# A block of PE matmul timing sweeps appended after the final output scaling, on reused SBUF and PSUM

A Trainium2 kernel in Tile, reviewed for correctness before it was run.

## The reference

~~~python
import jax, jax.numpy as jnp
from jax import lax
import numpy as np
D_MODEL = 2048
BATCH = 1
SEQ = 256
DEPTH = 1
DEC_BATCH = 8
DEC_SEQ = 1
PAST_LEN = 2048
PAGE_SIZE = 128
POOL_WIDTH = D_MODEL // 4
POOL_WINDOWS = (2, 4, 8, 16)
POOL_GROUPS = len(POOL_WINDOWS)
POOL_GROUP_DIM = POOL_WIDTH // POOL_GROUPS
POOL_BUF = max(POOL_WINDOWS) - 1
LRU_WIDTH = D_MODEL // 2
LRU_BLOCKS = 8
LRU_BLOCK_DIM = LRU_WIDTH // LRU_BLOCKS
LRU_CONV = 4
LRU_C = 8.0
CONF_WIDTH = D_MODEL // 4
CONF_CONV = 31
D_FF = 4 * D_MODEL
N_BRANCH = 3
IN_COLS = POOL_WIDTH + 2 * LRU_WIDTH + 2 * CONF_WIDTH
EPS = 1e-6
kernel_name = "hybrid_pool_rglru_conformer_step"
def rms_norm(x, g):
    xf = x.astype(jnp.float32)
    y = xf * lax.rsqrt(jnp.mean(xf * xf, axis=-1, keepdims=True) + EPS)
    return (y * g.astype(jnp.float32)).astype(x.dtype)
def layer_norm(x, g, b):
    xf = x.astype(jnp.float32)
    mu = jnp.mean(xf, axis=-1, keepdims=True)
    var = jnp.mean(jnp.square(xf - mu), axis=-1, keepdims=True)
    y = (xf - mu) * lax.rsqrt(var + EPS)
    return (y * g.astype(jnp.float32) + b.astype(jnp.float32)).astype(x.dtype)
def causal_dwconv(buf, x, w, b):
    ext = jnp.concatenate([buf.astype(x.dtype), x], axis=1)
    out = lax.conv_general_dilated(
        ext, w[:, None, :].astype(x.dtype), window_strides=(1,), padding='VALID',
        dimension_numbers=('NWC', 'WIO', 'NWC'), feature_group_count=x.shape[-1])
    k1 = w.shape[0] - 1
    return out + b.astype(x.dtype), ext[:, ext.shape[1] - k1:]
def pool_mixer(u, buf, start_pos, w_grp, scale):
    B, T, P = u.shape
    ext = jnp.concatenate([buf.astype(u.dtype), u], axis=1)
    cs = jnp.cumsum(ext.astype(jnp.float32), axis=1)
    cs = jnp.concatenate([jnp.zeros((B, 1, P), jnp.float32), cs], axis=1)
    end = cs[:, POOL_BUF + 1:POOL_BUF + 1 + T]
    pos = (start_pos + jnp.arange(T)).astype(jnp.float32)
    pooled = []
    for gi, w in enumerate(POOL_WINDOWS):
        sl = slice(gi * POOL_GROUP_DIM, (gi + 1) * POOL_GROUP_DIM)
        s = end[:, :, sl] - cs[:, POOL_BUF + 1 - w:POOL_BUF + 1 - w + T, sl]
        cnt = jnp.minimum(jnp.float32(w), pos + 1.0)
        pooled.append(s / cnt[None, :, None])
    d = jnp.concatenate(pooled, axis=-1) - u.astype(jnp.float32)
    d = d.astype(u.dtype).reshape(B, T, POOL_GROUPS, POOL_GROUP_DIM)
    y = jnp.einsum('btgc,gcd->btgd', d, w_grp).reshape(B, T, P) * scale
    return y, ext[:, ext.shape[1] - POOL_BUF:]
def rg_lru(x, h0, start_pos, w_a, b_a, w_x, b_x, lam):
    B, T, R = x.shape
    xb = x.reshape(B, T, LRU_BLOCKS, LRU_BLOCK_DIM)
    gate_r = jax.nn.sigmoid((jnp.einsum('btnc,ncd->btnd', xb, w_a).reshape(B, T, R) + b_a).astype(jnp.float32))
    gate_i = jax.nn.sigmoid((jnp.einsum('btnc,ncd->btnd', xb, w_x).reshape(B, T, R) + b_x).astype(jnp.float32))
    log_a = -LRU_C * gate_r * jax.nn.softplus(-lam.astype(jnp.float32))
    reset = ((start_pos + jnp.arange(T)) == 0)[None, :, None]
    a = jnp.where(reset, 0.0, jnp.exp(log_a))
    mult = jnp.where(reset, 1.0, jnp.sqrt(-jnp.expm1(2.0 * log_a)))
    bterm = x.astype(jnp.float32) * gate_i * mult
    bterm = bterm.at[:, 0].add(a[:, 0] * h0.astype(jnp.float32))
    def combine(l, r):
        return (l[0] * r[0], r[0] * l[1] + r[1])
    _, h = lax.associative_scan(combine, (a, bterm), axis=1)
    return h, h[:, -1]
def hybrid_layer(x, pool_buf, lru_buf, lru_h, conf_buf, start_pos, W):
    (g_mix, w_in, w_pool_grp, pool_scale, w_pool_br, w_lru_conv, b_lru_conv,
     w_lru_a, b_lru_a, w_lru_x, b_lru_x, lru_lambda, w_lru_br, w_conf_conv,
     b_conf_conv, g_conf, b_conf, w_conf_br, w_gate, b_gate, w_out, g_mlp,
     w_up, w_down) = W
    xn = rms_norm(x, g_mix)
    z = xn @ w_in
    c0 = POOL_WIDTH
    c1 = c0 + LRU_WIDTH
    c2 = c1 + LRU_WIDTH
    c3 = c2 + CONF_WIDTH
    u_pool, u_lru, u_gel, c_a, c_b = z[..., :c0], z[..., c0:c1], z[..., c1:c2], z[..., c2:c3], z[..., c3:]
    y_pool, new_pool = pool_mixer(u_pool, pool_buf, start_pos, w_pool_grp, pool_scale)
    y_pool = y_pool @ w_pool_br
    xc, new_lru_buf = causal_dwconv(lru_buf, u_lru, w_lru_conv, b_lru_conv)
    h, h_last = rg_lru(xc, lru_h, start_pos, w_lru_a, b_lru_a, w_lru_x, b_lru_x, lru_lambda)
    y_lru = (h.astype(x.dtype) * jax.nn.gelu(u_gel, approximate=True)) @ w_lru_br
    v = c_a * jax.nn.sigmoid(c_b)
    vc, new_conf = causal_dwconv(conf_buf, v, w_conf_conv, b_conf_conv)
    y_conf = jax.nn.silu(layer_norm(vc, g_conf, b_conf)) @ w_conf_br
    gates = jax.nn.sigmoid(xn @ w_gate + b_gate)
    g_a, g_b, g_c = jnp.split(gates, N_BRANCH, axis=-1)
    x = x + (g_a * y_pool + g_b * y_lru + g_c * y_conf) @ w_out
    hid = jnp.square(jax.nn.relu(rms_norm(x, g_mlp) @ w_up))
    x = x + hid @ w_down
    return x, new_pool, new_lru_buf, h_last.astype(x.dtype), new_conf
def setup_inputs(seed: int = 0) -> dict:
    key = jax.random.key(seed)
    ks = jax.random.split(key, 40)
    f32 = jnp.float32
    def nrm(k, shape, scale):
        return jax.random.normal(k, shape, f32) * scale
    D, L = D_MODEL, DEPTH
    p = 1.0 / (1.0 + 0.0)
    a0 = jax.random.uniform(ks[0], (L, LRU_WIDTH), f32, 0.9, 0.999)
    s = a0 ** (1.0 / LRU_C)
    lru_lambda = jnp.log(s) - jnp.log1p(-s)
    return {
        "x_prompt": nrm(ks[1], (BATCH, SEQ, D), 1.0),
        "x_sample": nrm(ks[2], (DEC_BATCH, DEC_SEQ, D), 1.0),
        "state_pool": nrm(ks[3], (L, DEC_BATCH, POOL_BUF, POOL_WIDTH), 1.0),
        "state_lru_conv": nrm(ks[4], (L, DEC_BATCH, LRU_CONV - 1, LRU_WIDTH), 1.0),
        "state_lru_h": nrm(ks[5], (L, DEC_BATCH, LRU_WIDTH), 0.5),
        "state_conf_conv": nrm(ks[6], (L, DEC_BATCH, CONF_CONV - 1, CONF_WIDTH), 1.0),
        "g_mix": 1.0 + nrm(ks[7], (L, D), 0.05),
        "w_in": nrm(ks[8], (L, D, IN_COLS), D ** -0.5),
        "w_pool_grp": nrm(ks[9], (L, POOL_GROUPS, POOL_GROUP_DIM, POOL_GROUP_DIM), POOL_GROUP_DIM ** -0.5),
        "pool_scale": 1.0 + nrm(ks[10], (L, POOL_WIDTH), 0.1),
        "w_pool_br": nrm(ks[11], (L, POOL_WIDTH, D), POOL_WIDTH ** -0.5),
        "w_lru_conv": nrm(ks[12], (L, LRU_CONV, LRU_WIDTH), LRU_CONV ** -0.5),
        "b_lru_conv": nrm(ks[13], (L, LRU_WIDTH), 0.02),
        "w_lru_a": nrm(ks[14], (L, LRU_BLOCKS, LRU_BLOCK_DIM, LRU_BLOCK_DIM), LRU_BLOCK_DIM ** -0.5),
        "b_lru_a": nrm(ks[15], (L, LRU_WIDTH), 0.02),
        "w_lru_x": nrm(ks[16], (L, LRU_BLOCKS, LRU_BLOCK_DIM, LRU_BLOCK_DIM), LRU_BLOCK_DIM ** -0.5),
        "b_lru_x": nrm(ks[17], (L, LRU_WIDTH), 0.02),
        "lru_lambda": lru_lambda,
        "w_lru_br": nrm(ks[18], (L, LRU_WIDTH, D), LRU_WIDTH ** -0.5),
        "w_conf_conv": nrm(ks[19], (L, CONF_CONV, CONF_WIDTH), CONF_CONV ** -0.5),
        "b_conf_conv": nrm(ks[20], (L, CONF_WIDTH), 0.02),
        "g_conf": 1.0 + nrm(ks[21], (L, CONF_WIDTH), 0.05),
        "b_conf": nrm(ks[22], (L, CONF_WIDTH), 0.02),
        "w_conf_br": nrm(ks[23], (L, CONF_WIDTH, D), CONF_WIDTH ** -0.5),
        "w_gate": nrm(ks[24], (L, D, N_BRANCH * D), D ** -0.5),
        "b_gate": nrm(ks[25], (L, N_BRANCH * D), 0.02),
        "w_out": nrm(ks[26], (L, D, D), D ** -0.5),
        "g_mlp": 1.0 + nrm(ks[27], (L, D), 0.05),
        "w_up": nrm(ks[28], (L, D, D_FF), D ** -0.5),
        "w_down": nrm(ks[29], (L, D_FF, D), 0.5 * D_FF ** -0.5),
        "g_final": 1.0 + nrm(ks[30], (D,), 0.05),
    }
def reference(x_prompt, x_sample, state_pool, state_lru_conv, state_lru_h, state_conf_conv,
              g_mix, w_in, w_pool_grp, pool_scale, w_pool_br, w_lru_conv, b_lru_conv,
              w_lru_a, b_lru_a, w_lru_x, b_lru_x, lru_lambda, w_lru_br, w_conf_conv,
              b_conf_conv, g_conf, b_conf, w_conf_br, w_gate, b_gate, w_out, g_mlp,
              w_up, w_down, g_final):
    Bp = x_prompt.shape[0]
    dt = x_prompt.dtype
    xp, xs = x_prompt, x_sample
    pool_p, lconv_p, lh_p, cconv_p = [], [], [], []
    pool_s, lconv_s, lh_s, cconv_s = [], [], [], []
    for l in range(DEPTH):
        W = (g_mix[l], w_in[l], w_pool_grp[l], pool_scale[l], w_pool_br[l], w_lru_conv[l],
             b_lru_conv[l], w_lru_a[l], b_lru_a[l], w_lru_x[l], b_lru_x[l], lru_lambda[l],
             w_lru_br[l], w_conf_conv[l], b_conf_conv[l], g_conf[l], b_conf[l], w_conf_br[l],
             w_gate[l], b_gate[l], w_out[l], g_mlp[l], w_up[l], w_down[l])
        xp, a1, a2, a3, a4 = hybrid_layer(
            xp,
            jnp.zeros((Bp, POOL_BUF, POOL_WIDTH), dt),
            jnp.zeros((Bp, LRU_CONV - 1, LRU_WIDTH), dt),
            jnp.zeros((Bp, LRU_WIDTH), dt),
            jnp.zeros((Bp, CONF_CONV - 1, CONF_WIDTH), dt),
            0, W)
        pool_p.append(a1); lconv_p.append(a2); lh_p.append(a3); cconv_p.append(a4)
        xs, b1, b2, b3, b4 = hybrid_layer(
            xs, state_pool[l], state_lru_conv[l], state_lru_h[l], state_conf_conv[l],
            PAST_LEN, W)
        pool_s.append(b1); lconv_s.append(b2); lh_s.append(b3); cconv_s.append(b4)
    y_prompt = rms_norm(xp, g_final)
    y_sample = rms_norm(xs, g_final)
    return (y_prompt, y_sample,
            jnp.stack(pool_p), jnp.stack(lconv_p), jnp.stack(lh_p), jnp.stack(cconv_p),
            jnp.stack(pool_s), jnp.stack(lconv_s), jnp.stack(lh_s), jnp.stack(cconv_s))
_drawn_inputs = setup_inputs
def setup_inputs(seed=0):
    import zlib
    import numpy as np
    out = dict(_drawn_inputs(seed))
    spreads = {}
    factors = {'b_lru_a': 8.0,
     'b_lru_x': 7.645,
     'b_conf_conv': 4.512,
     'g_conf': 3.502,
     'b_conf': 8.0,
     'b_gate': 8.0,
     'g_mlp': 2.914}
    for name, (base, spread) in spreads.items():
        noise = np.random.default_rng([zlib.crc32(name.encode()), seed]).standard_normal(out[name].shape)
        drawn = base * np.exp(spread * noise) if base else spread * noise
        out[name] = __import__('jax').numpy.asarray(drawn.astype(out[name].dtype))
    for name, factor in factors.items():
        out[name] = (out[name] * factor).astype(out[name].dtype)
    return out
~~~

## The kernel before

This version passed the check below.

Parts that the change does not touch are left out, as marked.

~~~python
from contextlib import ExitStack
import numpy as np
import concourse.bass as bass
import concourse.tile as tile
from concourse import mybir
from concourse._compat import with_exitstack
F32 = mybir.dt.float32
F32R = mybir.dt.float32r
AF = mybir.ActivationFunctionType
ALU = mybir.AluOpType
AX = mybir.AxisListType
P = 128
D = 2048
TP = 256
TS = 8
N = TP + TS
KD = D // P
EPS = 1e-6
LN_EXP = "natural_log_exp_and_others"
ROOT = "abs_reciprocal_sqrt_and_small"
GELU_C = 1.5957691216057308
GELU_K = 0.044715
_PARAMS = [("pool_scale", 4), ("w_lru_conv", 32), ("b_lru_conv", 8), ("b_lru_a", 8),
# ... lines 24 to 29 left out
NPAR = _at
TAIL = 376
S_SMALL = 4 * TAIL
S_LC, S_H = S_SMALL, S_SMALL + 256
S_IN = 1824
O_POOL, O_LC, O_CC, O_H = 1824, 1884, 1908, 2028
S_OUT = 2036
PITCH = 640
SKEW = 56
HEAD = N + 512
FIRST = 8
CH = 1024
NRAW = 6
NHI = 4
LRU_AT = ((4, 1), (4, 3), (4, 5), (4, 6))
WARM = 17
LEAD = 4
SINGLE = 16
AHEAD = 3
def first_at(c):
    return KD + c * (2 * N + CH)
def weight_plan():
    groups = [("w_in", 0, 16, m) for m in (1, 2, 0, 3, 4, 6, 5)]
# ... lines 53 to 71 left out
def hybrid_step(ctx: ExitStack, tc: tile.TileContext, first, par_in, st_in, wall, y_out, st_out):
    nc = tc.nc
    cpool = ctx.enter_context(tc.tile_pool(name="cpool", bufs=1))
    psum = ctx.enter_context(tc.tile_pool(name="psum", bufs=8, space=bass.MemoryType.PSUM))
# ... lines 76 to 78 left out
    raw = cpool.tile([P, NRAW, CH], F32, name="raw")
    whi = cpool.tile([P, NHI, CH], F32R, name="whi")
    wlo = cpool.tile([P, NHI, CH], F32R, name="wlo")
    par = cpool.tile([P, NPAR], F32, name="par")
    rstd = cpool.tile([P, N], F32, name="rstd")
    a_all = cpool.tile([P, KD * PITCH], F32R, name="A")
    b_all = [cpool.tile([P, 4 * PITCH], F32, name=f"tmp{i}", tag=f"B{i}") for i in range(4)]
    qtmp = cpool.tile([P, 8 * PITCH], F32, name="qtmp", tag="Q")
    L = cpool.tile([P, 8 * PITCH], F32R, name="L", tag="L")
    X = cpool.tile([P, KD, N], F32, name="X")
    B = [b[:, :8 * N].rearrange("p (a n) -> p a n", a=8) for b in b_all]
    G = cpool.tile([P, 24, N], F32, name="G")
    st = cpool.tile([P, S_OUT - S_SMALL], F32, name="st")
    ones = cpool.tile([P, P], F32, name="ones")
    ones_r = cpool.tile([P, P], F32R, name="ones_r")
    eps = cpool.tile([P, 1], F32, name="eps")
    sp = cpool.tile([P, 16], F32, name="sp")
    gfin = cpool.tile([P, KD], F32, name="gfin")
    def pv(name, i=None, n=1):
        a, b = PCOL[name]
        return par[:, a:b] if i is None else par[:, a + i:a + i + n]
    def part(t, k, a, n):
        at = k * PITCH + SKEW + a
        return t[:, at:at + n]
    def low(t, k):
# ... lines 104 to 108 left out
    def two_of(t, k, a):
        return t[:, k * PITCH:(k + 2) * PITCH].rearrange("p (k c) -> p k c", k=2)[:, :, SKEW + a:SKEW + a + N]
    def lows(t, k):
        return two_of(t, k, 0)
    def highs(t, k):
        return two_of(t, k, N)
    def A(k):
        return high(a_all, k) if k < KD else low(a_all, k - KD)
    def acc():
        return psum.tile([P, 512], F32, name="acc", tag="acc")
    def tokens(ps):
        return ps[:, TS:TS + N]
    side, joined = cpool.tile([P, 4, TS], F32, name="side"), []
    def join(ps, by_act):
        t = side[:, len(joined) % 4, :]
        joined.append(t)
        if by_act:
            nc.scalar.copy(t, ps[:, :TS])
        else:
            nc.vector.tensor_copy(t, ps[:, :TS])
        nc.vector.tensor_tensor(ps[:, N:N + TS], ps[:, N:N + TS], t, op=ALU.add)
    spare = nc.const_aps.tensor(1.0, [P, 2 * P], dtype=mybir.dt.bfloat16)
    Gf = G.rearrange("p a n -> p (a n)")
    pext = qtmp[:, 2900:2900 + 4 * (15 + TP)].rearrange("p (g n) -> p g n", g=4)
# ... lines 133 to 136 left out
    def dma_pair(p):
# ... lines 138 to 140 left out
        if 2 * p >= SINGLE and chunks[2 * p][3] == chunks[2 * p + 1][3] == CH:
            nc.sync.dma_start(raw[:, s:s + 2, :], wall[p - FIRST // 2].rearrange("p (a c) -> p a c", a=2))
        else:
            for h in range(2):
                if chunks[2 * p + h][3]:
                    dma_part(2 * p + h, 0, chunks[2 * p + h][3])
    def dma_part(c, a, b):
        src = wall[c // 2 - FIRST // 2, :, c % 2 * CH:] if c >= FIRST else first[:, first_at(c) + 2 * N:]
        nc.sync.dma_start(raw[:, c % NRAW, a:b], src[:, a:b])
    head = [b_all[i] for i in (1, 2)]
    gm = head[0]
    def head_at(k):
        return (KD if k < 2 else 0) + k % 2 * HEAD
    def head_x(k):
        return head[k // 2][:, head_at(k):head_at(k) + N]
    def head_w(k):
        return head[k // 2][:, head_at(k) + N:head_at(k) + HEAD]
    def dma_head(k):
        a, b = head_at(k) * (k > 0), head_at(k) + HEAD
        at = KD * (k > 1) + k // 2 * 2 * HEAD
        nc.sync.dma_start(head[k // 2][:, a:b], first[:, at + a:at + b])
    def dma_x(c):
        at = first_at(c)
        nc.sync.dma_start(X[:, 2 * c:2 * c + 2, :], first[:, at:at + 2 * N].rearrange("p (k n) -> p k n", n=N))
    def split(j, half=None):
        if j >= len(chunks) or not chunks[j][3]:
            return
        r, h, lo = raw[:, j % NRAW, :], whi[:, j % NHI, :], wlo[:, j % NHI, :]
        s = slice(0, chunks[j][3])
        if half is not None:
            s = slice(half * 512, half * 512 + 512)
        nc.scalar.copy(h[:, s], r[:, s])
        nc.vector.tensor_tensor(lo[:, s], r[:, s], f(h[:, s]), op=ALU.subtract)
    def head_half(k, h):
        s = slice(k % 2 * 512 + h * 256, k % 2 * 512 + h * 256 + 256)
        return whi[:, k // 2, s], wlo[:, k // 2, s], head_w(k)[:, h * 256:h * 256 + 256]
    def cast_head(k, h):
        hi, _, w = head_half(k, h)
# ... lines 179 to 182 left out
    ALIKE = (False, N, 2 * N), (True, N, 2 * N), (False, 0, N)
    MIXED = (False, TP, 2 * N), (True, N, 2 * N), (False, 0, TP)
    TURNED = MIXED[1], MIXED[0], MIXED[2]
    def turned(gi, c, kt, m):
        return groups[gi][2] == 16 and groups[gi][0] != groups[gi - 1][0] and 8 * c + 4 * kt + m in (0, 13)
    def mm(ps, hi, lo, x, what, start, stop=False):
        low_w, a, b = what
        o = TS + N - (b - a) if b > N else TS
        nc.tensor.matmul(ps[:, o:o + b - a], lo if low_w else hi, x[:, a:b], start=start, stop=stop,
                         skip_group_check=True)
    def mm3(ps, hi, lo, x, first, last, form):
        for k in range(3):
# ... lines 195 to 244 left out
    def total_fold(pk, tmp, total):
        up, low = slice(0, 64), slice(64, P)
        nc.scalar.copy(tmp[up], total[low])
        nc.vector.tensor_tensor(total[up], total[up], tmp[up], op=ALU.add)
# ... lines 249 to 251 left out
    def ones_mm(pk):
        ps = acc()
        nc.tensor.matmul(ps[:, :N], ones_r, pk, start=True, stop=True)
        return ps
    def rms_close(pk):
# ... lines 257 to 264 left out
    nc.scalar.preload_act_table_set(LN_EXP)
    warm = acc()
    for _ in range(WARM):
        nc.tensor.matmul(warm[:, :2 * P], spare[:, :P], spare, start=True, stop=True)
    for c in range(2, 6):
        dma_x(c)
        dma_part(c, 0, CH)
    el = b_all[0][:, :8 * (TP + 3)].rearrange("p (a n) -> p a n", a=8)
    nc.gpsimd.memset(el[:, :, 0:3], 0.0)
    nc.gpsimd.memset(vext[:, :, 0:30], 0.0)
    nc.gpsimd.memset(pext[:, :, 0:15], 0.0)
    sq4 = G[:, 20:24, :]
    def x_of(k):
        return head_x(k) if k < 4 else X[:, k, :]
    def x_high(k):
        if k < 2:
            nc.vector.tensor_scalar(A(k), x_of(k), gm[:, k:k + 1], None, op0=ALU.mult)
        else:
            nc.scalar.activation(A(k), x_of(k), AF.Copy, scale=gm[:, k:k + 1])
    def x_low(k):
# ... lines 285 to 289 left out
    def x_squares(j):
        t = sq4 if j == 0 else G[:, 4 * (j % 2):4 * (j % 2) + 4, :]
        if j:
            nc.scalar.activation(t, X[:, 4 * j:4 * j + 4, :], AF.Square)
        else:
            for i in range(2):
                a = head_at(2 * i)
# ... lines 297 to 312 left out
    def softplus():
# ... lines 314 to 317 left out
        nc.scalar.activation(w, t0, AF.Exp, scale=-1.0)
        nc.vector.tensor_scalar(t0, w, 2.0, None, op0=ALU.add)
        nc.vector.reciprocal(t1, t0)
        nc.vector.tensor_scalar(t4, lam, -1.0, 0.0, op0=ALU.mult, op1=ALU.max)
        eng = nc.gpsimd
        eng.tensor_tensor(t0, w, t1, op=ALU.mult)
        eng.tensor_tensor(t1, t0, t0, op=ALU.mult)
# ... lines 325 to 340 left out
    def state_move(i, move):
        move(tails[i], slice(i * TAIL, (i + 1) * TAIL))
    XC = G[:, 0:8, :]
    W = 15 + TP
    TM, GEL, RA, _ = B
    H = RA
    l_at = []
    def LH():
        if not l_at:
            l_at.append(cpool.tile([P, 8 * PITCH], F32R, name="LH", tag="L"))
        return l_at[0]
    def two(c):
        return slice(2 * c, 2 * c + 2)
    def lru_x_copy(ct, ps):
        nc.vector.tensor_copy(CT[:, ct, :], ps[:, :N])
        spend(dve=0.42)
    def lru_x_scale():
        for d, c in ((el[:, 0:4, 3:], slice(0, TP)), (st_lc[:, 0:4, :, 3], slice(TP, N))):
            nc.vector.tensor_tensor(d, CT[:, :, c], rstd[:, None, c].to_broadcast([P, 4, d.shape[2]]), op=ALU.mult)
        spend(dve=1.4)
        lru_conv(range(4))
# ... lines 362 to 365 left out
    def lru_conv(cts):
        w0 = PCOL["w_lru_conv"][0]
        cs = slice(cts[0], cts[0] + len(cts))
        def first(ct):
            w = w0 + 4 * ct + 3
# ... lines 371 to 378 left out
        for k in range(3):
            dst = (RA, GEL)[k % 2]
            stage("lru", "act", 0.5, [lambda ct=ct, k=k, d=dst: product(ct, k, d) for ct in cts], 0 if k == 0 else 1)
            if k:
                stage("lru", "dve", 1.25, [lambda d=(RA, GEL)[1 - k % 2]: gather(d)], 0)
        stage("lru", "dve", 1.25, [lambda: gather(RA)])
    def lru_conv_sample():
        tmp = CT.rearrange("p c n -> p (c n)")[:, :256].rearrange("p (c b k) -> p c b k", c=8, b=8)
        xs = XC[:, :, TP:N]
        def products():
            wb = pv("w_lru_conv").rearrange("p (c k) -> p c k", c=8)[:, :, None, :].to_broadcast([P, 8, 8, 4])
            nc.gpsimd.tensor_tensor(tmp, st_lc, wb, op=ALU.mult)
            nc.gpsimd.tensor_copy(small(O_LC, 24).rearrange("p (c k) -> p c k", c=8), el[:, :, TP:TP + 3])
        def sums():
            nc.vector.tensor_reduce(xs, tmp, op=ALU.add, axis=AX.X)
            nc.vector.tensor_tensor(xs, xs, pv("b_lru_conv")[:, :, None].to_broadcast([P, 8, 8]), op=ALU.add)
        stage("lru", "pool", 1.0, [products])
        stage("lru", "dve", 0.5, [sums])
# ... lines 397 to 400 left out
    def lru_gate_mm(ct, c, j):
        assert "xc" in done
        hi, lo = whi[:, c % NHI, :], wlo[:, c % NHI, :]
        out = []
        for t in range(2):
            s = slice((2 * j + t) * P, (2 * j + t + 1) * P)
            ps = acc()
            mm3(ps, hi[:, s], lo[:, s], both(L, ct), True, True, ALIKE)
            out.append(ps)
        nc.scalar.activation(RA[:, ct, :], tokens(out[0]), AF.Sigmoid, bias=pv("b_lru_a", ct))
# ... lines 411 to 418 left out
    def lru_tail():
        S = []
        def scratch():
            scr = cpool.tile([P, 8 * PITCH], F32, name="lscr", tag="L")
# ... lines 423 to 427 left out
        def reset():
            nc.gpsimd.memset(TM[:, :, 0:1], 1.0)
            nc.gpsimd.memset(RA[:, :, 0:1], 0.0)
        def root(c):
            if not S:
# ... lines 433 to 444 left out
        def sample():
            hs = H[:, :, TP:N]
            nc.gpsimd.tensor_tensor(TM[:, :, TP:N], TM[:, :, TP:N], st_h, op=ALU.mult)
            nc.gpsimd.tensor_tensor(hs, hs, TM[:, :, TP:N], op=ALU.add)
            nc.gpsimd.tensor_copy(st_h, hs)
            nc.gpsimd.tensor_copy(small(O_H, 8), H[:, :, TP - 1])
        c4 = range(4)
        stage("lru", "act", 0.52, [lambda ct=ct: tanh(ct) for ct in range(8)], 0)
# ... lines 453 to 478 left out
    CT = G[:, 12:16, :]
    SG = G[:, 16:20, :]
    VC = G[:, 20:24, :]
# ... lines 482 to 487 left out
    def scaled():
        nc.vector.tensor_tensor(SG, SG, rstd[:, None, :].to_broadcast([P, 4, N]), op=ALU.mult)
        spend(dve=1.25)
    def ca_evac(ct, ps):
# ... lines 492 to 494 left out
    def conf():
# ... lines 496 to 507 left out
        def products():
            wb = pv("w_conf_conv").rearrange("p (c k) -> p c k", c=4)[:, :, None, :].to_broadcast([P, 4, 8, 31])
            for ct in g4:
                nc.gpsimd.tensor_tensor(tmp[:, ct], st_cc[ct], wb[:, ct], op=ALU.mult)
            nc.gpsimd.tensor_copy(small(O_CC, 120).rearrange("p (c k) -> p c k", c=4), vext[:, :, TP:TP + 30])
        def sums():
            nc.vector.tensor_reduce(vs, tmp, op=ALU.add, axis=AX.X)
            nc.vector.tensor_tensor(vs, vs, pv("b_conf_conv")[:, :, None].to_broadcast([P, 4, 8]), op=ALU.add)
        def total(src):
            nc.gpsimd.tensor_tensor(CT[:, 0:2, :], src[:, 0:2, :], src[:, 2:4, :], op=ALU.add)
            nc.gpsimd.tensor_tensor(CT[:, 0, :], CT[:, 0, :], CT[:, 1, :], op=ALU.add)
        kept = []
        def mean():
# ... lines 521 to 523 left out
        def wide(i):
            return CT[:, i, None, :].to_broadcast([P, 2, N])
        def act(ct):
            nc.scalar.activation(SG[:, ct, :], VC[:, ct, :], AF.Sigmoid, bias=pv("b_conf", ct), scale=pv("g_conf", ct))
# ... lines 528 to 530 left out
        def mul(ct):
            nc.gpsimd.tensor_tensor(VC[:, ct, :], VC[:, ct, :], SG[:, ct, :], op=ALU.mult)
        q = "conf"
        stage(q, "pool", 2.6, [products])
        stage(q, "act", 0.5, [lambda ct=ct: start(ct) for ct in g4])
        stage(q, "dve", 1.4, [sums])
        for k in range(30):
            stage(q, "act", 0.5, [lambda ct=ct, k=k: product(ct, k, (CT, SG)[k % 2]) for ct in g4], 0 if k else 1)
            if k:
                stage(q, "dve", 1.25, [lambda k=k: gather((CT, SG)[1 - k % 2])])
# ... lines 541 to 569 left out
    DU = G[:, 8:12, :]
    q_at = []
    def Q():
        if not q_at:
            q_at.append(cpool.tile([P, 8 * PITCH], F32R, name="Q", tag="Q"))
        return q_at[0]
    def pooling():
        def part(i, g0):
            return (pext, Sa, Sb, Sa, Sb)[i][:, g0 - (i in (2, 4)):, :]
        def add(i):
            lo = 1 << i
            dst, src = part(i + 1, i), part(i, i)
            nc.gpsimd.tensor_tensor(dst[:, :, 2 * lo - 1:], src[:, :, 2 * lo - 1:], src[:, :, lo - 1:W - lo],
                                    op=ALU.add)
        def rows():
            nc.gpsimd.tensor_copy(small(O_POOL, 60).rearrange("p (c k) -> p c k", c=4),
                                  pext[:, :, TP:TP + 15])
        def diff(gi):
# ... lines 588 to 597 left out
        stage("pool", "pool", 2.0, [lambda i=i: add(i) for i in range(4)])
        stage("pool", "pool", 0.3, [rows], 0)
        stage("pool", "dve", 0.8, [lambda gi=gi: diff(gi) for gi in range(4)])
        stage_split("pool", 2, lambda c: highs(Q(), 2 * c), lambda c: lows(Q(), 2 * c), lambda c: DU[:, 2 * c:2 * c + 2, :])
        mark("pool", "pool")
    def grp_mm(c):
        assert "pool" in done
        hi, lo = whi[:, c % NHI, :], wlo[:, c % NHI, :]
        for gi in range(4):
            s = slice(gi * P, (gi + 1) * P)
            ps = acc()
            mm3(ps, hi[:, s], lo[:, s], both(Q(), gi), True, True, ALIKE)
            nc.scalar.activation(DU[:, gi, :], tokens(ps), AF.Copy, scale=pv("pool_scale", gi))
        stage_split("pool", 2, lambda c: highs(Q(), 2 * c), lambda c: lows(Q(), 2 * c), lambda c: DU[:, 2 * c:2 * c + 2, :])
        mark("pool", "grp")
    M = []
    def bpart(k):
        if not M:
            M.extend(cpool.tile([P, 4 * PITCH], F32R, name=f"xn2{i}", tag=f"B{i}") for i in range(4))
# ... lines 617 to 623 left out
    def partial(k):
        return (TM if k < 8 else RA)[:, k % 8, :]
    def gate_evac(br, g, m, ps):
        assert {"b_term", "grp"} <= done and (br != 1 or g % 2 == 0 or "lru" in done) and ("conf" in done or br < 2 or g < 3)
# ... lines 628 to 634 left out
    def branch_evac(br, g, m, ps):
# ... lines 636 to 640 left out
        if br == 1:
            nc.gpsimd.tensor_tensor(partial(k), t, gate_tile(0, g, m), op=ALU.add)
            spend(pool=0.8)
        if br == 2:
            nc.gpsimd.tensor_tensor(t, t, partial(k), op=ALU.add)
            spend(pool=0.8)
            later_split(A(k), A(16 + k), t, 3, 2)
# ... lines 648 to 657 left out
    def out_evac(m, whole):
# ... lines 659 to 670 left out
        later(m % 4 // 2 + 1, other)
        if m == KD - 1:
            later(4, lambda: total_fold(high(LH(), 0), G[:, 10, :], sq2))
            later(6, lambda: rms_close(high(LH(), 0)))
    def square_add(m, add=True):
        t = sq2 if m == 0 else G[:, 21 + m % 3, :]
        nc.scalar.activation(t, X[:, m, :], AF.Square)
        if m and add:
            nc.gpsimd.tensor_tensor(sq2, sq2, t, op=ALU.add)
    def hid(q, k):
        if q % 2 == 0:
            return a_all, k
        return (LH() if k < 8 else Q()), k % 8
    def up_evac(q, m, ps):
        hi, lo = high(*hid(q, m)), low(*hid(q, m))
# ... lines 686 to 697 left out
    def last_evac(whole):
        m = KD - 1
        for s in (slice(0, N // 2), slice(N // 2, N)):
            x = X[:, m, s]
            nc.vector.tensor_tensor(x, x, tokens(whole)[:, s], op=ALU.add)
            if s.start:
                add_side(m, whole)
            nc.vector.tensor_tensor(G[:, 11, s], x, x, op=ALU.mult)
    def add_side(m, whole):
        x = X[:, m, TP:]
        nc.vector.tensor_tensor(x, x, whole[:, :TS], op=ALU.add)
    def into_x(m, whole):
        nc.vector.tensor_tensor(X[:, m, :], X[:, m, :], tokens(whole), op=ALU.add)
        add_side(m, whole)
    def down_evac(q, m, whole):
        into_x(m, whole)
        spend(dve=0.4)
        if q == 3:
            def rest():
                square_add(m, m < KD - 2)
                nc.scalar.activation(X[:, m, :], X[:, m, :], AF.Copy, scale=gfin[:, m:m + 1])
            later(0 if m >= KD - 4 else 1 + m % 4 // 2, rest)
    def group(gi):
        name, k0, _, m = groups[gi]
        if name == "w_in":
            def rhs(i):
                return both(a_all, i)
            fn = {0: pool_evac, 1: lru_x_copy, 2: lambda c, p: lru_x_evac(4 + c, p), 3: gel_evac,
                  4: lambda c, p: gel_evac(4 + c, p), 5: ca_evac, 6: cb_evac}[m]
            return rhs, fn
        if name == "w_gate":
            return (lambda i: both(a_all, i)), (lambda c, p: gate_evac(m // 4, m % 4, c, p))
        if name == "w_pool_br":
            assert "grp" in done
            return (lambda i: both(Q(), i)), (lambda c, p: branch_evac(0, m, c, p))
        if name == "w_lru_br":
            assert "lru" in done
            return (lambda i: both(LH(), i)), (lambda c, p: branch_evac(1, m, c, p))
        if name == "w_conf_br":
            assert "conf" in done
            return (lambda i: both(Q(), 4 + i)), (lambda c, p: branch_evac(2, m, c, p))
        if name == "w_out":
            return (lambda i: both(a_all, i)), (lambda c, p: out_evac(m * 4 + c, p))
        if name == "w_up":
            return (lambda i: both(*bpart(i))), (lambda c, p: up_evac(m // 4, (m % 4) * 4 + c, p))
        q = k0 // 16
        return (lambda i: both(*hid(q, i))), (lambda c, p: down_evac(q, m * 4 + c, p))
    def after(gi):
        name, _, _, m = groups[gi]
        if name == "w_in":
            if m == 2:
                lru_conv(range(4, 8))
                lru_conv_sample()
                mark("lru", "conv")
                stage_split("lru", 4, lambda c: highs(L, 2 * c), lambda c: lows(L, 2 * c),
                            lambda c: XC[:, two(c), :])
                mark("lru", "xc")
            elif m == 5:
                conf()
            elif m == 0:
                pooling()
            elif m in (3, 4):
                if m == 4:
                    gelu(0)
                    gelu(2)
                    stage_split("lru", 4, lambda c: highs(LH(), 2 * c), lambda c: lows(LH(), 2 * c),
                                lambda c: GEL[:, two(c), :])
                    mark("lru", "lru")
    def by_operand(i, kt, rhs, pss):
        x = rhs(2 * i + kt)
        for k in (0, 2, 1):
            for m in range(4):
                s = slice(kt * 512 + m * P, kt * 512 + (m + 1) * P)
                mm(pss[m], whi[:, i % NHI, s], wlo[:, i % NHI, s], x, ALIKE[k], i == kt == k == 0)
    def tile_mm(i, c, kt, m, rhs, pss, stop, form=MIXED):
        s = slice(kt * 512 + m * P, kt * 512 + (m + 1) * P)
        mm3(pss[m], whi[:, i % NHI, s], wlo[:, i % NHI, s], rhs(2 * c + kt), c == 0 and kt == 0, stop,
            form)
    for k in range(4):
        cast_head(k, 0)
        x_high(k)
        cast_head(k, 1)
        x_low(k)
        for h in range(2):
            rest_head(k, h)
    x_tile(4)
    x_tile(5)
    split(2, 0)
    split(2, 1)
    for c in (6, 7):
        dma_x(c)
        dma_part(c, 0, CH)
    pss = None
    for i, ch in enumerate(chunks):
        now[0] = i
        if i < 5:
            x_tile(2 * i + 6)
            x_tile(2 * i + 7)
        for half in (0, 1) if i < 2 else (None,):
            split(i + AHEAD, half)
        if i == 12:
            softplus()
            again = first[:, KD:KD + 4 * HEAD].rearrange("p (k c) -> p k c", k=4)[:, :, :N]
            nc.sync.dma_start(X[:, 0:4, :], again)
            nc.vector.tensor_scalar(gfin, pv("g_final"), -0.5, None, op0=ALU.mult)
        if i % 2 == 0:
            dma_pair((i + 8) // 2)
        if i == 2:
            nc.sync.dma_start(par, par_in)
            nc.sync.dma_start(small(S_SMALL, S_IN - S_SMALL), st_in[:, S_SMALL:])
        if 13 <= i < 17:
            state_move(i - 13, lambda t, s: nc.sync.dma_start(t, st_in[:, s]))
        kind, gi, c, _ = ch
        if kind == "dense":
            rhs, fn = group(gi)
            name = groups[gi][0]
            n = groups[gi][2] // 2
            if c == 0:
                pss = [acc() for _ in range(4)]
            if i < len(chunks) - 2:
                for kt in range(2):
                    if i < LEAD:
                        by_operand(i, kt, rhs, pss)
                    for m in range(4 * (i < LEAD), 4):
                        tile_mm(i, c, kt, m, rhs, pss, c == n - 1 and kt == 1,
                                    ALIKE if not gi else TURNED if turned(gi, c, kt, m) else MIXED)
            elif i == len(chunks) - 1:
                for m in range(4):
                    for b in range(4):
                        tile_mm(i - 1 + b // 2, c - 1 + b // 2, b % 2, m, rhs, pss, b == 3)
            if c == n - 1:
                for m in range(4):
                    if (gi, m) == (len(groups) - 1, 3):
                        last_evac(pss[m])
                    else:
                        if gi and name not in ("w_out", "w_down"):
                            join(pss[m], name in ("w_in", "w_conf_br"))
                        fn(m, pss[m] if name in ("w_out", "w_down") else tokens(pss[m]))
                after(gi)
        elif kind == "lru":
            for j in range(2):
                lru_gate_mm(2 * gi + j, i, j)
            if gi == 3:
                lru_tail()
        elif kind == "grp":
            grp_mm(i)
        if i == len(chunks) - 4:
            nc.scalar.preload_act_table_set(ROOT)
        if 136 <= i < 140:
            state_move(i - 136, lambda t, s: nc.sync.dma_start(st_out[:, s], t))
        if i == 140:
            nc.sync.dma_start(st_out[:, S_SMALL:], st)
        if 5 <= i < 9:
            x_squares(i - 5)
        if i == 9:
            later(0, x_sum)
        if i == 12:
            later(0, x_rms)
        run_bg()
    while delayed:
        now[0] += 1
        run_bg()
    assert not any(queues.values())
    H2 = N // 2
    half = [slice(0, H2), slice(H2, N)]
    ps = [acc(), acc()]
    for h in range(2):
        for k, t in enumerate((20, 21 + (KD - 2) % 3, 11)):
            nc.tensor.matmul(ps[h][:, :H2], ones, G[:, t, half[h]], start=k == 0, stop=k == 2)
    out = [cpool.tile([P, 4 * PITCH], F32, name=f"y{h}", tag=f"B{h}")[:, :KD * H2]
           .rearrange("p (k n) -> p k n", k=KD) for h in range(2)]
    last = [acc(), acc()]
    pool_r, tn = G[:, 10, :], G[:, 9, :]
    seed = [rstd[:, half[0]], acc()[:, :H2]]
    for h in range(2):
        nc.scalar.activation(rstd[:, half[h]], ps[h][:, :H2], AF.Abs_reciprocal_sqrt, bias=eps)
    nc.scalar.copy(seed[1], rstd[:, half[1]])
    def newton(h):
        r, t, u = rstd[:, half[h]], tn[:, half[h]], acc()[:, :H2]
        nc.vector.scalar_tensor_tensor(u, ps[h][:, :H2], EPS, r, op0=ALU.add, op1=ALU.mult)
        nc.vector.tensor_tensor(t, u, r, op=ALU.mult)
        nc.vector.scalar_tensor_tensor(last[h][:, :H2], t, -3.0, seed[h], op0=ALU.add, op1=ALU.mult)
        nc.scalar.activation(pool_r[:, half[h]], t, AF.Copy, bias=-3.0)
    def pool_factor(h):
        nc.gpsimd.tensor_tensor(pool_r[:, half[h]], pool_r[:, half[h]], rstd[:, half[h]], op=ALU.mult)
    def scaled(eng, h, a, n):
        s = slice(a, a + n)
        by = last[h][:, :H2] if eng is nc.vector else pool_r[:, half[h]]
        eng.tensor_tensor(out[h][:, s, :], X[:, s, half[h]], by[:, None, :].to_broadcast([P, n, H2]), op=ALU.mult)
        (nc.sync if eng is nc.vector else nc.scalar).dma_start(y_out[:, h, s, :], out[h][:, s, :])
    newton(0)
    pool_factor(0)
    nc.scalar.activation(X[:, KD - 1, :], X[:, KD - 1, :], AF.Copy, scale=gfin[:, KD - 1:KD])
    for a, n in ((0, 3), (3, 3), (6, 4)):
        scaled(nc.vector, 0, a, n)
    scaled(nc.gpsimd, 0, 10, 4)
    newton(1)
    scaled(nc.gpsimd, 0, 14, 2)
    pool_factor(1)
    for a, n in ((0, 4), (4, 4), (8, 5)):
        scaled(nc.vector, 1, a, n)
    scaled(nc.gpsimd, 1, 13, 3)
def _vec(a):
    return a.reshape(-1, P).T
def _taps(a):
    k, c = a.shape
    return a.reshape(k, c // P, P).transpose(2, 1, 0).reshape(P, -1)
def _rows(a, pad):
    b, r, c = a.shape
    out = np.zeros((P, c // P, b, r + pad), a.dtype)
    out[..., :r] = a.reshape(b, r, c // P, P).transpose(3, 2, 0, 1)
    return out.reshape(P, -1)
def _stream(w):
    groups, chunks = weight_plan()
    out = np.zeros((len(chunks) // 2, P, 2, CH), w["w_in"].dtype)
    blocks = np.stack([w["w_lru_a"], w["w_lru_x"]], 1)
    for i, (kind, gi, c, n) in enumerate(chunks):
        if kind == "dense":
            name, k0, _, m = groups[gi]
            a = w[name][(k0 + 2 * c) * P:(k0 + 2 * c + 2) * P, m * 512:(m + 1) * 512].reshape(2, P, 512)
        elif kind == "lru":
            a = blocks[2 * gi:2 * gi + 2].reshape(4, P, P)
        elif kind == "grp":
            a = w["w_pool_grp"]
        else:
            continue
        out[i // 2, :, i % 2, :n] = a.transpose(1, 0, 2).reshape(P, n)
    return out.reshape(-1, P, 2 * CH)
def kernel(**inputs):
    import concourse.bacc as _bacc
    from concourse.bass_utils import run_bass_kernel_spmd as _run
    a = {n: np.asarray(v) for n, v in inputs.items()}
    tok = np.concatenate([a["x_prompt"][0], a["x_sample"][:, 0]], 0)
    count = np.array([1.0 / (t + 1) for t in range(16)], np.float32)
    par = []
    for n, _ in _PARAMS:
        if n == "count":
            par.append(np.broadcast_to(count, (P, 16)))
        elif n in ("w_lru_conv", "w_conf_conv"):
            par.append(_taps(a[n][0]))
        else:
            par.append(_vec(a[n].reshape(-1)))
    par = np.ascontiguousarray(np.concatenate(par, 1))
    big = np.concatenate([_rows(a["state_pool"][0], 1).reshape(P, 4, -1),
                          _rows(a["state_conf_conv"][0], 1).reshape(P, 4, -1)], 2).reshape(P, -1)
    st = np.ascontiguousarray(np.concatenate([big, _rows(a["state_lru_conv"][0], 1),
                                              _rows(a["state_lru_h"][0][:, None, :], 0)], 1))
    wall = _stream({n: a[n][0] for n in ("w_in", "w_pool_grp", "w_pool_br", "w_lru_a", "w_lru_x", "w_lru_br",
                                         "w_conf_br", "w_gate", "w_out", "w_up", "w_down")})
    x = list(tok.reshape(N, KD, P).transpose(1, 2, 0))
    w = wall[:FIRST // 2].reshape(FIRST // 2, P, 2, 2, 512).transpose(0, 2, 3, 1, 4).reshape(KD, P, 512)
    first = [_vec(a["g_mix"][0])]
    for k in range(4):
        first += [x[k], w[k]]
    for k in range(4, KD, 2):
        first += [x[k], x[k + 1], w[k], w[k + 1]]
    first = np.ascontiguousarray(np.concatenate(first, 1))
    wall = np.ascontiguousarray(wall[FIRST // 2:])
    nc = _bacc.Bacc("TRN2", target_bir_lowering=False, num_devices=1, dynamic_dma_scratch_size=1024)
    arrays = {"first_dram": first, "par_dram": par, "st_dram": st, "wall_dram": wall}
    args = [nc.dram_tensor(n, v.shape, mybir.dt.from_np(v.dtype), kind="ExternalInput").ap()
            for n, v in arrays.items()]
    args.append(nc.dram_tensor("y_dram", (P, 2, KD, N // 2), F32, kind="ExternalOutput").ap())
    args.append(nc.dram_tensor("so_dram", (P, S_OUT), F32, kind="ExternalOutput").ap())
    with tile.TileContext(nc) as tc:
        hybrid_step(tc, *args)
    r = _run(nc, [arrays], core_ids=[0])
    y, so = r.results[0]["y_dram"], r.results[0]["so_dram"]
    y = y.reshape(P, 2, KD, N // 2).transpose(1, 3, 2, 0).reshape(N, D)
    yp = np.ascontiguousarray(y[:TP])[None]
    ys = np.ascontiguousarray(y[TP:])[:, None]
    tails = so[:, :S_SMALL].reshape(P, 4, TAIL)
    def rows_s(v, c, k):
        v = v.reshape(P, c, TS, k)[..., 1:]
        return np.ascontiguousarray(v.transpose(2, 3, 1, 0).reshape(1, TS, k - 1, c * P))
    def rows_p(at, c, k):
        v = so[:, at:at + c * k].reshape(P, c, k)
        return np.ascontiguousarray(v.transpose(2, 1, 0).reshape(1, 1, k, c * P))
    h_s = np.ascontiguousarray(so[:, S_H:S_H + 64].reshape(P, 8, TS).transpose(2, 1, 0).reshape(1, TS, 1024))
    h_p = np.ascontiguousarray(so[:, O_H:O_H + 8].T.reshape(1, 1, 1024))
    return (yp, ys, rows_p(O_POOL, 4, 15), rows_p(O_LC, 8, 3), h_p, rows_p(O_CC, 4, 30),
            rows_s(tails[:, :, :128], 4, 16), rows_s(so[:, S_LC:S_LC + 256], 8, 4), h_s, rows_s(tails[:, :, 128:], 4, 31))
~~~

## The change

After the outputs have been scaled and sent, the kernel runs a series of matmuls on constant data to see how PE speed depends on the operands. The sweeps vary the moving count, repeated and strided reads, gapped pieces, the stationary width, alternation of bf16 with float32r, and 64-row and 32-row operands. The block reuses the slot of the activation tile, the two weight buffers and four PSUM tiles. Nothing it computes reaches an output, so the results stay those of the version before.

~~~diff
--- before.py
+++ after.py
@@ -896,8 +896,70 @@
     pool_factor(1)
     for a, n in ((0, 4), (4, 4), (8, 5)):
         scaled(nc.vector, 1, a, n)
     scaled(nc.gpsimd, 1, 13, 3)
+    bench = cpool.tile([P, KD * PITCH], F32R, name="bench", tag="A")
+    nc.vector.memset(f(bench), 1.0)
+    nc.gpsimd.memset(f(whi), 1.0)
+    nc.gpsimd.memset(f(wlo), 1.0)
+    banks = [acc() for _ in range(4)]
+    wflat = whi.rearrange("p a c -> p (a c)")
+    xb = bench.bitcast(mybir.dt.bfloat16)
+    wb = wlo.rearrange("p a c -> p (a c)").bitcast(mybir.dt.bfloat16)
+    def send(j, n, r, m=P, w=0, bank=None, rows=slice(0, P)):
+        s = wflat[rows, 32 + w + j % 14 * P:32 + w + j % 14 * P + m]
+        nc.tensor.matmul(banks[j // 3 % 4 if bank is None else bank][:m, :n], s, r, start=True, stop=True,
+                         skip_group_check=True)
+    def repeated(x, n, by):
+        return bench[:, 40 + x:40 + x + n // by, None].to_broadcast([P, n // by, by])
+    def strided(x, n, by):
+        t = bench[:, 40 + x:40 + x + n * by]
+        return t.rearrange("p (a c) -> p a c", c=by)[:, :, 0]
+    def pieces(x, n, piece, pitch):
+        return bench[:, 40 + x:40 + x + n // piece * pitch].rearrange("p (a c) -> p a c", c=pitch)[:, :, :piece]
+    def plain(x, n):
+        return bench[:, 40 + x:40 + x + n]
+    for j in range(60):
+        send(j, 264, plain(0, 264))
+    for n in (256, 264, 384, 512):
+        for by in (2, 4, 8):
+            for x in (0, 8):
+                for j in range(16):
+                    send(j, n, repeated(x, n, by))
+        for by in (2, 3, 4, 8):
+            for x in (0, 8):
+                for j in range(16):
+                    send(j, n, strided(x, n, by))
+    for n in (320, 384, 512):
+        for pitch in (40, 56):
+            for x in range(0, 64, 8):
+                for j in range(14):
+                    send(j, n, pieces(x, n, 16, pitch))
+    for n in (384, 512):
+        for m in (112, 120, 124, 128):
+            for x in range(0, 64, 16):
+                for j in range(14):
+                    send(j, n, plain(x, n), m)
+    for n in (256, 264, 272):
+        for x in range(0, 64, 16):
+            for j in range(20):
+                if j % 2:
+                    nc.tensor.matmul(banks[j // 3 % 4][:, :n], wb[:, j * P:j * P + P], xb[:, 64 + x:64 + x + n],
+                                     start=True, stop=True, skip_group_check=True)
+                else:
+                    send(j, n, plain(x, n))
+    for n in (128, 256, 264, 512):
+        for j in range(24):
+            rows = slice(64 * (j % 2), 64 * (j % 2) + 64)
+            send(j, n, bench[rows, 40:40 + n], bank=j % 4, rows=rows)
+    for n in (256, 264, 512):
+        for j in range(32):
+            rows = slice(32 * (j % 4), 32 * (j % 4) + 32)
+            if j % 4 < 3:
+                send(j, n, bench[rows, 40:40 + n], bank=j % 4, rows=rows)
+    for n in (256, 264, 512):
+        for j in range(16):
+            send(j, n, bench[:64, 40:40 + n], bank=j % 4, rows=slice(0, 64))
 def _vec(a):
     return a.reshape(-1, P).T
 def _taps(a):
     k, c = a.shape
~~~

## The check

The check is the build for the chip, then a run in the instruction-level simulator with its race detector on. The run must end, and the outputs must be finite and agree with the reference within bounds. The ways it can end:

A. it passes
B. a data race: two accesses to the same memory (SBUF, PSUM or DRAM) that nothing orders, a PSUM bank conflict among them
C. a semaphore race: a wait that different increments can meet, or an increment or clear that is not ordered with a wait and can change what the wait sees
D. deadlock or hang: instructions wait on each other for ever, whether the build finds the cycle, the simulator stops, or the run times out
E. NaN or inf turns up in an output or on the way
F. wrong values: finite, but they differ from the reference by more than the check allows
G. a read of memory that was never written or still holds another tile's data, or an access out of bounds
H. the build refuses the kernel: no space, an operand or instruction that the hardware rules do not allow, or a check of the builder such as low-precision accumulation
I. the chip stops the program with an error

## The review, before the run

The computed part is unchanged, and the new lines write only `bench`, `whi`, `wlo` and four `acc()` tiles. No DMA to `y_out` or `st_out` reads any of them. Wrong values are therefore unlikely. The open question is whether the build accepts the new instructions and the reuse of memory.

**SBUF space.**
- `bench` is 16 × 640 × 4 = 40960 bytes per partition.
- The visible tiles already add up to about 228 KB of the 229376 bytes, so `bench` fits only by sharing the slot of `a_all`.
- `a_all` is made with `name="A"` and no tag, and `bench` uses `tag="A"`. They share if the tag defaults to the given name, which is the likely reading.

**Reuse of the slot.** The last readers of `a_all` are the `w_down` matmuls with q = 2, because `hid` returns `a_all` only for even q. Nothing after `bench` touches `a_all`. Tile makes the memset wait for its release.

**`whi` and `wlo`.** These are the same tiles written again. The Pool memsets are ordered after the last weight matmuls by Tile's write-after-read tracking, and the sweep matmuls are ordered after the memsets. All 4096 columns are written. The highest column read is 32 + 13·128 + 128 = 1824, and through the bf16 view 20·128 = 2560 of 8192.

**Bounds in `bench` (10240 columns).**
- `strided(8, 512, 8)` ends at 40 + 8 + 4096 = 4144.
- `pieces(56, 512, 16, 56)` ends at 40 + 56 + 32·56 = 1888.
- The rearranges divide evenly: 320, 384 and 512 are multiples of 16, and 256, 264, 384 and 512 are multiples of 8.

**PSUM slots.**
- The tail uses `ps` (2), `last` (2), `seed[1]` and two `u` tiles, which is 7. The four `banks` make 11 for 8 slots.
- Every earlier tile has its final reader in the tail, and none of those readers waits for a sweep. The banks therefore get slots as the earlier tiles are released, with no cycle.
- The largest output is 512 fp32, exactly one bank. No bank is read, and every matmul has `start=True`.

**Row tiles and banks.**
- Two row tiles must not write one bank at the same time. With `bank=j % 4` and rows set by `j % 2` or `j % 4`, each bank belongs to one row tile within a sweep.
- At the change from 64 to 32 rows, bank 1 passes from rows 64–127 (j = 21) to rows 32–63 (j = 1). Between them come j = 22, 23 and 0, and j = 22 covers rows 0–63. The Trainium skill (TensorE page) says matmuls start and complete in program order.
- Start partition 96 is skipped by `if j % 4 < 3`.

**Numerics.** The value 1.0 read as bf16 is the pair 0 and 1, so no NaN can arise. Float32r sums are at most 128.

**Semaphores and time.** There are no hand-written semaphores. About 2500 matmuls are added and no runtime loop.

**Doubtful: operand rules.**
- The visible mains pass `x[:, a:b]`, a plain slice, as the float32r moving operand. The sweeps add step 0 (`to_broadcast`), steps 2, 3, 4 and 8, and three-dimensional operands against a two-dimensional output.
- They also add M = 112, 120 and 124, and K = 64 and 32 at partitions 32 and 64. Inner counts and output counts are all even, and the outputs start at column 0.
- The pages state no rule against these forms; a builder rule special to float32r could refuse one.
- `nc.vector.memset(f(bench), 1.0)` writes as F32 what matmuls then read as F32R. Elsewhere the visible operands are written as F32R. A builder that insists on rounded producers would object, although 1.0 is exact.
- `send` carries an offset `w` that no call sets. This looks like the remainder of an earlier sweep with the same setup, which lends some trust to the memsets and the tag.

The least trusted place is the pair `repeated` and `strided` as float32r moving operands, followed by the F32 memsets.

Chances: A 0.55, B 0.03, C 0.01, D 0.02, E 0.01, F 0.01, G 0.02, H 0.34, I 0.01.

Forecast: A

## The result

The version failed with a data race.

~~~text
PsumBankConflict: PSUM bank conflict (core 0): PE WRITE(acc_14730) and the earlier PE WRITE(acc_14730) both use PSUM bank 3, partitions 0-31, and nothing orders them: the earlier instruction is PE instruction #13962 and engine PE is only synchronized with PE instructions through #11432. PSUM collision: two Tensor Engine matmuls from different row tiles (stationary operands at SBUF partitions 64 and 0, tiling mode 64x128) write the same PSUM bank quadrant (partitions 0-127 and 0-127) without ordering. The PE array runs different row tiles of one tiling mode concurrently; on trn2 this is NRT error 1004 (PSUM_COLLISION) at 4 or more fp32 columns per matmul and silently wrong sums at 1-2 columns. Order the two with a semaphore wait, or put them on different banks. (neuron-cc's scheduler fences such pairs, in a pass concourse does not run; Tile serializes the accesses to each PSUM bank.)
Prior Instruction I-17142 :  PE Matmult out=[dt.float32@acc_14730_set:[[512, 128], [1, 512]]] in=[dt.float32r@bench_14725_set+655400:[[10240, 64], [1, 512]], dt.float32r@whi_64_set+263072:[[4096, 64], [1, 128]]] start_tensor_calc=True stop_tensor_calc=True tile_size=(64, 128) tile_position=(64, 0) 
Current Instruction I-17218 :  PE Matmult out=[dt.float32@acc_14730_set:[[512, 128], [1, 256]]] in=[dt.float32r@bench_14725_set+40:[[10240, 64], [1, 256]], dt.float32r@whi_64_set+160:[[4096, 64], [1, 128]]] start_tensor_calc=True stop_tensor_calc=True tile_size=(64, 128) tile_position=(0, 0) 
~~~

## The repair

A later version passed the same check. Against the failing version:

~~~diff
--- before.py
+++ after.py
@@ -952,19 +952,19 @@
             rows = slice(64 * (j % 2), 64 * (j % 2) + 64)
             send(j, n, bench[rows, 40:40 + n], bank=j % 4, rows=rows)
     for n in (256, 264, 512):
         for j in range(32):
             rows = slice(32 * (j % 4), 32 * (j % 4) + 32)
             if j % 4 < 3:
                 send(j, n, bench[rows, 40:40 + n], bank=j % 4, rows=rows)
     for n in (256, 264, 512):
         for j in range(16):
-            send(j, n, bench[:64, 40:40 + n], bank=j % 4, rows=slice(0, 64))
+            send(j, n, bench[:64, 40:40 + n], bank=j % 2 * 2, rows=slice(0, 64))
 def _vec(a):
     return a.reshape(-1, P).T
 def _taps(a):
     k, c = a.shape
     return a.reshape(k, c // P, P).transpose(2, 1, 0).reshape(P, -1)
 def _rows(a, pad):
     b, r, c = a.shape
     out = np.zeros((P, c // P, b, r + pad), a.dtype)
     out[..., :r] = a.reshape(b, r, c // P, P).transpose(3, 2, 0, 1)
~~~

## Why

The fault lies across two sweeps that both run with 64-row operands. The first sets `rows = slice(64 * (j % 2), 64 * (j % 2) + 64)` and `bank=j % 4`. Its odd trips write `banks[1]` and `banks[3]` from partitions 64–127, and its even trips write `banks[0]` and `banks[2]` from partitions 0–63. The last sweep, `send(j, n, bench[:64, 40:40 + n], bank=j % 4, rows=slice(0, 64))`, writes all four banks from partitions 0–63. `banks[1]` and `banks[3]` therefore receive both row tiles of the 64x128 mode.

The printed operands fix the trips.
- The earlier stationary offset is 263072 = 64·4096 + 928, and 928 = 32 + 7·128, so `j % 14` is 7. The output has 512 columns and the tile position is (64, 0).
- The later offset is 160 = 32 + 1·128, so `j % 14` is 1, with 256 columns and tile position (0, 0).
- The two names, I-17142 and I-17218, are 76 apart. From j = 21 of the n = 512 round there remain j = 22 and 23, then 3 · 24 = 72 sends of the 32-row sweep, then j = 0. Trip j = 1 of the last sweep is the 76th. The pair j = 7 and j = 15 gives the same offsets, but a distance of 104.

Both sends go to `banks[1]`. The tile number agrees. Before j = 21 of the n = 512 round, the block issues 60 + 896 + 672 + 448 + 240 + 93 = 2409 matmuls. With one number each, the first is 14733, so the four `banks` are 14729 to 14732 and `acc_14730` is the second. "PSUM bank 3" in the message is the physical bank, not `banks[3]`.

The 32-row sweep does not protect the pair. It writes `banks[1]` in between, from partitions 32–63, but brings no wait. The tool says PE is synchronized with PE only through #11432, while the earlier matmul is #13962, 2530 instructions later. The first send comes after #11432, so no wait inside the block up to the later matmul covers any of the sends. Every send rewrites its output and nothing reads it, so no other engine waits for a send within the block.

`banks[3]` had the same fault, between j = 23 of the n = 512 round and j = 3 of the last sweep. The 32-row sweep never touches that bank, because of `if j % 4 < 3`. The message reports only the pair on `banks[1]`.

The repair is the single line with `bank=j % 2 * 2`. The last sweep now writes only `banks[0]` and `banks[2]`, whose earlier 64-row writes all came from partitions 0–63. No bank then sees two row tiles of the 64x128 mode, so the conflicting pair is gone and not merely hidden. The price is that this sweep alternates over two banks instead of four. The diff changes nothing else, so the memsets, the repeated and strided operands and the slot reuse were not at fault.

The evidence does not settle why no wait was placed, since the message also says that Tile serializes accesses to each bank. It also does not show how the chip treats row tiles of different modes on one bank. That pattern occurs in both versions, and the check accepts it.

## On a chip

The rule is one of the chip: the Trainium skill (PSUM page) records that TensorE writes from different row tiles of one tiling mode into one bank and quadrant raise error 1004, or give silently wrong sums at 1-2 columns. Whether this pair would meet is not shown. 75 matmuls lie between the two and the TensorE page has matmuls complete in program order, so harm here looks unlikely, but no run on a chip is shown.

## The review in hindsight

The review knew the rule and put it under the right heading, but applied it too narrowly. Its step was "each bank belongs to one row tile within a sweep", followed by one boundary, "At the change from 64 to 32 rows". That boundary changes the tiling mode, and the rule concerns row tiles of one mode. The two 64-row sweeps, which do share a mode, were never compared.

A small table would have shown it. `banks[1]` and `banks[3]` get partitions 64–127 in the first 64-row sweep, and partitions 0–63 in the last, through `rows=slice(0, 64)` with `bank=j % 4`.

The review also closed the boundary with program order, which the race detector does not count as ordering between row tiles of one mode. Its doubt went to float32r operand forms, with H at 0.34 and B at 0.03. The build accepted those forms, and the simulator ran past them.

## What to carry to other kernels

Where matmuls use fewer than 128 rows, list for each PSUM bank every row tile that writes it over the whole kernel, grouped by tiling mode, and not only inside one loop. Two row tiles of one mode that write one bank and quadrant must not be left unordered: a wait, an explicit drain or different banks cure the pair; for row tiles of different modes this case shows only that the check accepts them. For a pair of one mode, matmuls of another mode in between are no ordering for the checker, and neither is program order on the PE. A bank number in a tool message need not be the kernel's own index; use operand offsets and instruction numbers to find the tile and the trip.
